# A change to a kernel

A Trainium2 kernel in raw Bass. Each change is traced through the code before it is run; then its result is given, and at the end why.

## The inputs

From the reference program:

~~~python
D_MODEL = 1024
BATCH = 1
SEQ = 1024
DEPTH = 1
HEAD_DIM = 64
N_Q_HEADS = 8
N_KV_HEADS = 2
GROUP = N_Q_HEADS // N_KV_HEADS
ATTN_WIDTH = N_Q_HEADS * HEAD_DIM
KV_WIDTH = N_KV_HEADS * HEAD_DIM
WINDOW = 128
BLOCK = 128
ROPE_THETA = 10000.0
LRU_WIDTH = D_MODEL // 2
LRU_HEADS = 8
LRU_BLOCK = LRU_WIDTH // LRU_HEADS
LRU_C = 8.0
CONV_WIDTH = 4
N_EXPERTS = 32
TOP_K = 4
D_EXPERT = D_MODEL
SWIGLU_LIMIT = 7.0
SWIGLU_ALPHA = 1.702
MOE_CHUNK = 128
NORM_EPS = 1e-6
NEG_INF = -1e30
IN_SPLITS = (ATTN_WIDTH, KV_WIDTH, KV_WIDTH, LRU_WIDTH, LRU_WIDTH, D_MODEL, D_MODEL)
IN_WIDTH = sum(IN_SPLITS)
kernel_name = "hybrid_swa_sink_rglru_moe_block"
_drawn_inputs = setup_inputs
def setup_inputs(seed: int = 0) -> dict:
    key = jax.random.key(seed)
    ks = jax.random.split(key, 24)
    f32 = jnp.float32
    nrm = lambda k, shape, scale: jax.random.normal(k, shape, f32) * scale
    a0 = jax.random.uniform(ks[9], (DEPTH, LRU_WIDTH), f32, 0.9, 0.999)
    s0 = a0 ** (1.0 / LRU_C)
    lru_lambda = jnp.log(s0) - jnp.log1p(-s0)
    return {
        "x": nrm(ks[0], (BATCH, SEQ, D_MODEL), 1.0),
        "positions": jnp.broadcast_to(jnp.arange(SEQ, dtype=jnp.int32), (BATCH, SEQ)),
        "norm_mix_g": 1.0 + nrm(ks[1], (DEPTH, D_MODEL), 0.02),
        "w_in": nrm(ks[2], (DEPTH, D_MODEL, IN_WIDTH), D_MODEL ** -0.5),
        "conv_w": nrm(ks[3], (DEPTH, CONV_WIDTH, LRU_WIDTH), CONV_WIDTH ** -0.5),
        "conv_b": nrm(ks[4], (DEPTH, LRU_WIDTH), 0.01),
        "w_rg": nrm(ks[5], (DEPTH, LRU_HEADS, LRU_BLOCK, LRU_BLOCK), LRU_BLOCK ** -0.5),
        "b_rg": nrm(ks[6], (DEPTH, LRU_WIDTH), 0.01),
        "w_ig": nrm(ks[7], (DEPTH, LRU_HEADS, LRU_BLOCK, LRU_BLOCK), LRU_BLOCK ** -0.5),
        "b_ig": nrm(ks[8], (DEPTH, LRU_WIDTH), 0.01),
        "lru_lambda": lru_lambda,
        "attn_sinks": nrm(ks[10], (DEPTH, N_Q_HEADS), 0.5),
        "w_attn_o": nrm(ks[11], (DEPTH, ATTN_WIDTH, D_MODEL), ATTN_WIDTH ** -0.5),
        "w_lru_o": nrm(ks[12], (DEPTH, LRU_WIDTH, D_MODEL), LRU_WIDTH ** -0.5),
        "w_out": nrm(ks[13], (DEPTH, D_MODEL, D_MODEL), D_MODEL ** -0.5),
        "norm_ffn_g": 1.0 + nrm(ks[14], (DEPTH, D_MODEL), 0.02),
        "w_router": nrm(ks[15], (DEPTH, D_MODEL, N_EXPERTS), D_MODEL ** -0.5),
        "b_router": nrm(ks[16], (DEPTH, N_EXPERTS), 0.01),
        "w_gate_up": nrm(ks[17], (DEPTH, N_EXPERTS, D_MODEL, 2 * D_EXPERT), D_MODEL ** -0.5),
        "b_gate_up": nrm(ks[18], (DEPTH, N_EXPERTS, 2 * D_EXPERT), 0.01),
        "w_down": nrm(ks[19], (DEPTH, N_EXPERTS, D_EXPERT, D_MODEL), D_EXPERT ** -0.5),
        "b_down": nrm(ks[20], (DEPTH, N_EXPERTS, D_MODEL), 0.01),
        "norm_final_g": 1.0 + nrm(ks[21], (D_MODEL,), 0.02),
    }
def setup_inputs(seed=0):
    import zlib
    import numpy as np
    out = dict(_drawn_inputs(seed))
    spreads = {}
    factors = {'b_rg': 22.093,
     'b_ig': 7.015,
     'attn_sinks': 8.0,
     'b_gate_up': 8.0,
     'b_down': 8.0,
     'norm_final_g': 7.556}
    for name, (base, spread) in spreads.items():
        noise = np.random.default_rng([zlib.crc32(name.encode()), seed]).standard_normal(out[name].shape)
        drawn = base * np.exp(spread * noise) if base else spread * noise
        out[name] = __import__('jax').numpy.asarray(drawn.astype(out[name].dtype))
    for name, factor in factors.items():
        out[name] = (out[name] * factor).astype(out[name].dtype)
    return out
~~~

## The kernel

This version passes the check below. Parts that the changes do not touch are left out, as marked.

~~~python
import concourse.bass as bass
from concourse import mybir
from contextlib import ExitStack
import math
SEQ, D = 1024, 1024
P = 128
NT = SEQ // P
KD = D // P
HALF = 512
N_Q, N_KV, HD = 8, 2, 64
GROUP = N_Q // N_KV
QW, KVW, LW = N_Q * HD, N_KV * HD, D // 2
LM = LW // P
CONV = 4
NE, TOPK = 32, 4
MAXS = 2 * NE
NJ = MAXS + 2
NU = 6
SLOTS = 8
TAIL = 32
QUART = P // TAIL
QC = D // QUART
UNIT = KD * HALF
SHIFT = 4
# ... lines 25 to 31 stand in the diff
PER_GATE = (3, 3, 3, 3, 0, 0, 0, 0)
BRANCH = [("x", m, th) for th in range(2) for m in range(LM)]
for q, m in enumerate((0, 2)):
    BRANCH += [("y", q, 0)] + [(g, m_, th) for m_ in (m, m + 1) for g in ("r", "i") for th in range(2)]
BRANCH += [("y", m, 0) for m in (2, 3)] + [("y", m, 1) for m in range(LM)]
IN_ORDER = ("x", "y", "kv", "q")
FAR = 4096
NEG_INF = -1e30
LRU_C = 8.0
LIMIT, ALPHA = 7.0, 1.702
GLU_LIMIT = LIMIT / (1.0 + math.exp(-LIMIT * ALPHA))
EPS = 1e-6
A_COLS = 6528
TWO_PI_PARTS = (6.28125, 0.00193500518798828125, 3.0199159819562e-07)
MAGIC = 12582912.0
def hybrid_decoder_block(nc, x, positions, norm_mix_g, w_in, conv_w, conv_b, w_rg, b_rg, w_ig, b_ig,
                         lru_lambda, attn_sinks, w_attn_o, w_lru_o, w_out, norm_ffn_g, w_router, b_router,
                         w_gate_up, b_gate_up, w_down, b_down, norm_final_g, inv_freq, out):
    f32, bf16, i32, u32 = mybir.dt.float32, mybir.dt.bfloat16, mybir.dt.int32, mybir.dt.uint32
    ALU, ACT = mybir.AluOpType, mybir.ActivationFunctionType
    AX = mybir.AxisListType.X
    ds = bass.ds
# ... lines 54 to 68 left out
    with ctx:
# ... lines 70 to 81 left out
        ring = sb("ring", [P, SLOTS * UNIT])
# ... lines 83 to 90 left out
        w_hi = over("w_hi", [P, NBUF, 2 * HALF], at_ring, 2 * UNIT)
        w_lo = over("w_lo", [P, NBUF, 2 * HALF], at_ring, 3 * UNIT)
# ... lines 93 to 127 left out
        bias3 = region_s[:, 0:1536].bitcast(bf16)
# ... lines 129 to 150 left out
        sgate = [[take(HALF) for _ in range(2)] for _ in range(2)]
# ... lines 152 to 156 left out
        o_hi, o_lo = pieces("o_hi", OBUF, HALF), pieces("o_lo", OBUF, HALF)
        ow_hi = pieces("ow_hi", 2 * GROUP, P)
        bstage = half_slot(4, 2)[:, 0:3 * D]
# ... lines 160 to 171 left out
        gsig = [take(HALF) for _ in range(2)]
        act_rows = [take(HALF) for _ in range(2)]
        glu = [take(HALF) for _ in range(2)]
# ... lines 175 to 225 left out
        psum = ctx.enter_context(nc.psum_tensor("psum", [P, 8 * HALF], f32))
        def bank(n, count=1):
            return psum[:, n * HALF:(n + count) * HALF]
# ... lines 229 to 247 left out
        gate_mm, sgate_done, merged_done = (sem(n) for n in ("gate_mm", "sgate_done", "merged_done"))
# ... lines 249 to 252 left out
        bias_in, bias_done, filled = sem("bias_in"), sem("bias_done"), sem("filled")
# ... lines 254 to 266 left out
        hi_done, lo_done, sub_mm, rows_lo_done, act_lo_done = (
            sem(n) for n in ("hi_done", "lo_done", "sub_mm", "rows_lo_done", "act_lo_done"))
# ... lines 269 to 289 left out
        def _(sp):
# ... lines 291 to 332 left out
            sp.dma_start(wo_sb[0], w_out_v[:, :, 0:HALF]).then_inc(wo_in[0], 16)
            sp.wait_ge(gate_mm, KD * KD)
            sp.dma_start(wo_sb[1], w_out_v[:, :, HALF:D]).then_inc(wo_in[1], 16)
            sp.wait_ge(o_mm, 16 * KD)
            def unit(i, e):
                col = (0, D, HALF, D + HALF, 0, HALF)[i]
                src = wgu_v if i < 4 else wdn_v
                s_ = src[:, e, :, col:col + HALF] if isinstance(e, int) else (
                    src[:, ds(e, 1), :, col:col + HALF].rearrange("p a k n -> p (a k) n"))
# ... lines 342 to 381 left out
        def _(pe):
# ... lines 383 to 396 left out
            def branch(n):
                kind, m, th = BRANCH[n]
                if n >= 4:
                    pe.wait_ge(branch_out, n - 3)
                cols, toks = slice(m * P, (m + 1) * P), slice(th * HALF, (th + 1) * HALF)
                if kind in ("r", "i"):
                    if kind == "r" and th == 0:
# ... lines 404 to 407 left out
                if kind == "x" and m == 0:
                    pe.wait_ge(hT_lo_done, 4 * (th + 1))
                for k in range(KD):
                    if m == 0 and th == 0:
                        pe.wait_ge(in_lo_done, IN_ORDER.index(kind) * KD + k + 1)
                    last = three(bank(4 + n % 4), hi[:, k, cols], lo[:, k, cols], hT_hi[:, k, toks], hT_lo[:, k, toks],
# ... lines 414 to 424 left out
            def project_kv(b, ks):
# ... lines 426 to 428 left out
                toks = slice(b * P, (b + 1) * P)
# ... lines 430 to 436 left out
            def project_q(b, ks):
                if b >= 1 and ks[0] == 0:
                    pe.wait_ge(rope_q_done, b)
                toks = slice(b * P, (b + 1) * P)
# ... lines 441 to 458 left out
            def scores(b):
# ... lines 460 to 465 left out
                for h in range(GROUP):
                    for at_, width, slot_ in keys:
                        for g in range(N_KV):
                            rows = slice(64 * g, 64 * g + 64)
                            c = h * 2 * P + at_ * P
                            last = mm(bank(2 + 2 * g, 2)[:, c:c + width * P], qT[rows, h, :],
                                      kT[rows, slot_ * P:(slot_ + width) * P], start=True, stop=True)
# ... lines 473 to 483 left out
            def values(b):
                pe.wait_ge(pT_done, 2 * b + 2)
                pe.wait_ge(v_done, b + 1)
                if b < NT - 2:
                    pe.wait_ge(score_read, 2 * (b + 1) + 1)
                else:
                    pe.wait_ge(rope_q_done, NT)
                if b == NT - 1:
                    pe.wait_ge(oT_done, NT - 1)
                for kb in range(2):
                    for g in range(N_KV):
                        last = mm(value_bank(b)[64 * g:64 * g + 64, :], vrow[:, (b + kb) % 4, 64 * g:64 * g + 64],
                                  pT[g][:, kb * HALF:(kb + 1) * HALF], start=(kb == 0), stop=(kb == 1))
                last.then_inc(pv_mm, 1)
            def gate_bank(th, q):
                return bank(2 + 2 * th + q)
            def out_bank(th, q):
                return bank((6 + 2 * th + q) % 8)
            def gate_piece(n):
                j, k = n // KD, n % KD
                first, final = k == 0, k == KD - 1
                hi, lo = g_hi[n % 2], g_lo[j % 2][:, k, :]
                if n == 0:
# ... lines 507 to 512 stand in the diff
                    for th in range(2):
                        mm(gate_bank(th, q), hi[:, cols], hT_lo[:, k, th * HALF:(th + 1) * HALF], start=False, stop=False)
                    for th in range(2):
                        last = mm(gate_bank(th, q), lo[:, cols], hT_hi[:, k, th * HALF:(th + 1) * HALF], start=False, stop=final)
                last.then_inc(gate_mm, 1)
            project_kv(0, range(KD))
            project_q(0, range(KD))
            for s in range(1, NT):
                project_q(s, range(0, 4))
                turn_qk(s - 1)
                project_q(s, range(4, 6))
                if s >= 2:
                    turn_prob(s - 2, 0)
                project_q(s, range(6, KD))
                scores(s - 1)
                project_kv(s, range(0, 4))
                if s >= 2:
                    turn_prob(s - 2, 1)
                project_kv(s, range(4, KD))
                if s >= 2:
                    values(s - 2)
# ... lines 534 to 544 left out
            gate_piece(4)
            values(NT - 1)
            for n in range(5, KD):
                gate_piece(n)
            pe.wait_ge(oT_done, NT)
            pe.wait_ge(lru_done, LM)
            def out_pieces(j, lo_, hi_):
                for p_ in range(16 * j + lo_, 16 * j + hi_):
                    r, th = p_ // 2, p_ % 2
                    k, q = r // 2 % GROUP, r % 2
                    if p_ == 0:
                        pe.wait_ge(pT_done, 2 * NT)
                    if p_ == 16 * j and j >= 1:
                        pe.wait_ge(merged_done, 2 * j)
                    pe.wait_ge(o_lo_done, p_ + 1)
                    lo = (wao_lo, wlo_lo)[q][:, k, j * P:(j + 1) * P]
                    three(out_bank(th, q), ow_hi[r % 8], lo, o_hi[p_ % OBUF], o_lo[p_ % OBUF],
                          k == 0, k == GROUP - 1).then_inc(o_mm, 1)
            for j in range(KD):
                if j == KD - 1:
                    out_pieces(j, 0, 16)
                    break
# ... lines 567 to 574 stand in the diff
            pe.wait_ge(merged_done, 2 * KD)
            def router_T(t):
                pe.wait_ge(h2_done, t + 1)
                if t >= 1:
                    pe.wait_ge(h2T_done, 2 * t - 1)
                for k in range(KD):
                    last = tr(bank(4, 2)[:, k * P:(k + 1) * P], h2[t % 2][:, k * P:(k + 1) * P], ident[:])
                last.then_inc(h2T_mm, 1)
            def router_mm(t):
                pe.wait_ge(h2T_done, 2 * t + 1)
                if t >= 1:
                    pe.wait_ge(logit_done, t)
                for k in range(KD):
                    q = k % QUART
                    last = mm(bank(6)[NE * q:NE * (q + 1), 0:P], wrt[:, k, :], h2T[:, k * P:(k + 1) * P],
                              start=(k < QUART), stop=(k >= QUART))
                last.then_inc(logit_mm, 1)
            def router_sum(t):
                pe.wait_ge(h2T_done, 2 * t + 2)
                mm(bank(6)[:, P:P + NE], part, eq[:], start=True, stop=True).then_inc(logit_mm, 1)
            def rank(t):
                pe.wait_ge(mask_done, t + 1)
# ... lines 597 to 602 left out
            for t in range(NT + 3):
                if t < NT:
# ... lines 605 to 607 left out
                    for half in range(2):
                        if half == 1 and t >= 2:
                            router_mm(t - 2)
                        for k in range(KD):
# ... lines 612 to 614 left out
                            right = slice(k * HALF, (k + 1) * HALF)
# ... lines 616 to 631 left out
                        mm(bank(5)[:, 0:2], first_hot[:, s, :], first_row[:, s, :], start=(s == 0), stop=False)
            for s in range(NT):
                last = mm(bank(1)[:, 0:NE], ones_b[:], mask_b[:, s, :], start=(s == 0), stop=(s == NT - 1))
            last.then_inc(count_mm, 1)
            pe.wait_ge(first_built, 2)
            for s in range(NT - 2, NT):
                last = mm(bank(5)[:, 0:2], first_hot[:, s, :], first_row[:, s, :], start=False, stop=(s == NT - 1))
            last.then_inc(count_mm, 1)
            def rows_turn():
                for k in range(KD):
                    last = tr(bank(6, 2)[:, k * P:(k + 1) * P], rows_g[:, k * P:(k + 1) * P], ident[:])
                last.then_inc(rowsT_mm, 1)
            pe.sem_inc(sub_mm, NBUF)
            pe.sem_inc(tgate_mm)
            pe.sem_inc(tup_mm)
            pe.sem_inc(tdown_mm)
            pe.wait_ge(slot_done, NT)
            pe.wait_ge(rows_in, 16)
            rows_turn()
            pe.wait_ge(columns_done, 1)
            for q in range(4):
                last = tr(bank(0)[0:1, q * P:(q + 1) * P], tab_c[:, q:q + 1], ident[:])
# ... lines 654 to 660 stand in the diff
                    _, _, tail, before, more, _, _ = load_step(pe, j)
                    def bias(dst, i, c, width, rows):
                        return mm(dst, sel_cur[0:96, 0:rows], bias3[0:96, BIAS_COL[i] + c:BIAS_COL[i] + c + width],
                                  start=False, stop=True)
                    def piece(n):
                        i, k0 = sub_unit(n)
                        buf = n % NBUF
                        hi, lo = (rows_hi, rows_lo) if i < 4 else (act_hi, act_lo)
                        pe.wait_ge(hi_done, j * SUBS + n + 1)
                        for q in range(2):
                            ks = slice((k0 + q) * P, (k0 + q + 1) * P)
                            wh = w_hi[:, buf, q * HALF:(q + 1) * HALF]
                            mm(bank(i), hi[:, ks], wh, start=(k0 + q == 0), stop=False)
                            mm(bank(i), lo[:, ks], wh, start=False, stop=False)
                        pe.wait_ge(lo_done, j * SUBS + n + 1)
                        for q in range(2):
                            last = mm(bank(i), hi[:, (k0 + q) * P:(k0 + q + 1) * P], w_lo[:, buf, q * HALF:(q + 1) * HALF],
                                      start=False, stop=False)
                        last.then_inc(sub_mm, 1)
                        if k0 + 2 == KD:
                            if i == 0:
                                pe.wait_ge(sel_ready, j + 1)
                            bias(bank(i), i, 0, HALF, P).then_inc(unit_mm[i], 1)
# ... lines 684 to 692 left out
                    for n in range(SUBS):
                        if n in ACT_T:
                            half = ACT_T.index(n)
# ... lines 696 to 734 left out
        def _(act):
# ... lines 736 to 743 left out
            def hT_high(t):
                act.wait_ge(xT_done, t + 1)
                act.activation(hT_hi[:, :, t * P:(t + 1) * P], bank(2 * (t % 2), 2).rearrange("p (k n) -> p k n", k=KD),
                               ACT.Copy).then_inc(hT_hi_done, 1)
            def in_high(dst, src, arrived):
                act.wait_ge(arrived, 16)
                for k in range(KD):
                    act.activation(dst[:, k, :], src[:, k, :], ACT.Copy, scale=gmix[:, k:k + 1]).then_inc(in_hi_done, 1)
            def branch_copy(n):
                kind, m, th = BRANCH[n]
                act.wait_ge(branch_mm, n + 1)
                if kind in ("r", "i"):
                    dst = xr[:, m, 3 + th * HALF:3 + (th + 1) * HALF] if kind == "r" else igate[:, m, th * HALF:(th + 1) * HALF]
                    act.activation(dst, bank(4 + n % 4), ACT.Sigmoid, bias=(brg if kind == "r" else big)[:, m:m + 1]).then_inc(branch_out, 1)
                else:
                    dst = xr[:, m, 3 + th * HALF:3 + (th + 1) * HALF] if kind == "x" else lruT[:, m, th * HALF:(th + 1) * HALF]
                    act.activation(dst, bank(4 + n % 4), ACT.Copy).then_inc(branch_out, 1)
# ... lines 761 to 806 left out
            def gate_high(n):
# ... lines 808 to 812 left out
                act.activation(g_hi[n % 2], g_sb[j % 2][:, k, :], ACT.Copy, scale=gmix[:, k:k + 1]).then_inc(gate_hi, 1)
            def qkT_out(b):
# ... lines 815 to 817 left out
                act.activation(qT, bank(6), ACT.Copy).then_inc(qkT_done, 1)
                act.activation(kT[:, (b + 1) % 4 * P:((b + 1) % 4 + 1) * P], bank(7)[:, 0:P], ACT.Copy).then_inc(qkT_done, 1)
            def pT_out(b, g):
# ... lines 821 to 823 left out
                act.activation(pT[g], bank(6, 2), ACT.Copy).then_inc(pT_done, 1)
# ... lines 825 to 832 left out
            def oT_out(b):
# ... lines 834 to 836 left out
                act.activation(oT[:, :, b * P:(b + 1) * P], value_bank(b).rearrange("p (h q) -> p h q", h=GROUP),
                               ACT.Copy).then_inc(oT_done, 1)
# ... lines 839 to 857 left out
            gate_high(5)
            pT_out(NT - 1, 1)
            oT_out(NT - 1)
            def weight_high(r):
                j, k, q = r // 8, r // 2 % 4, r % 2
                if r < 2:
                    act.wait_ge((wao_in, wlo_in)[q], (32, 16)[q])
                if r >= 8:
                    act.wait_ge(o_mm, 2 * (r - 8) + 2)
                act.activation(ow_hi[r % 8], (wao_sb, wlo_sb)[q][:, k, j * P:(j + 1) * P], ACT.Copy).then_inc(ow_hi_done, 1)
            def out_high(p_):
                r, th = p_ // 2, p_ % 2
                k, q = r // 2 % 4, r % 2
                if p_ == 0:
                    act.wait_ge(oT_done, NT)
                if p_ >= OBUF:
                    act.wait_ge(o_mm, p_ - OBUF + 1)
                act.activation(o_hi[p_ % OBUF], (oT, lruT)[q][:, k, th * HALF:(th + 1) * HALF], ACT.Copy).then_inc(o_hi_done, 1)
            def sigmoids(j):
                act.wait_ge(gate_mm, KD * (j + 1))
                if j >= 1:
                    act.wait_ge(merged_done, 2 * j)
# ... lines 880 to 885 stand in the diff
            for r in range(1, 8):
                weight_high(r)
            for p_ in range(OBUF):
                out_high(p_)
            for j in range(KD):
                last = j == KD - 1
# ... lines 892 to 898 stand in the diff
                    break
                gate_high((j + 1) * KD + 1)
                for p_ in range(4, 7):
                    out_high(16 * j + p_)
                weight_high(8 * (j + 1))
                weight_high(8 * (j + 1) + 1)
                for k in range(2, KD):
                    gate_high((j + 1) * KD + k)
                    if k < 5:
                        for p_ in range(3 * k + 1, 3 * k + 4):
                            out_high(16 * j + p_)
                    weight_high(8 * (j + 1) + k)
                for p_ in range(OBUF):
                    out_high(16 * (j + 1) + p_)
            def h2T_out(t):
                act.wait_ge(h2T_mm, t + 1)
                if t >= 1:
                    act.wait_ge(logit_mm, 2 * t - 1)
                act.activation(h2T, bank(4, 2), ACT.Copy).then_inc(h2T_done, 1)
            def part_out(t):
                act.wait_ge(logit_mm, 2 * t + 1)
                act.activation(part, bank(6)[:, 0:P], ACT.Copy).then_inc(h2T_done, 1)
            def wo_high(q):
# ... lines 922 to 925 left out
                cols = slice((q % 4) * D, (q % 4 + 1) * D)
                act.activation(wo_hi[half][:, cols], wo_sb[half].rearrange("p k n -> p (k n)")[:, cols],
                               ACT.Copy).then_inc(wo_hi_done, 1)
            def merged_high(t):
# ... lines 930 to 933 left out
                act.activation(m_hi[t % 2][:], merged[:, :, t * P:(t + 1) * P], ACT.Copy).then_inc(m_hi_done, 1)
# ... lines 935 to 939 left out
            merged_high(0)
            for q in range(2, 8):
                wo_high(q)
            merged_high(1)
            for t in range(NT):
                if t >= 2:
                    part_out(t - 2)
                act.wait_ge(x2_done, t + 1)
                if t >= 2:
                    act.wait_ge(h2T_mm, t - 1)
                    act.wait_ge(h2_out[t % 2], 16 * (t // 2))
                act.activation(h2[t % 2], xb[t % 2], ACT.Square, accum_out=ssq[:, 1, t:t + 1]).then_inc(ssq_done, 1)
                act.wait_ge(ssq_done, NT + t + 1)
                act.activation(rms[:, 1, t:t + 1], ssq[:, 1, t:t + 1], ACT.Sqrt, bias=eps[:], scale=1.0 / D).then_inc(rms_done, 1)
                if t + 2 < NT:
                    merged_high(t + 2)
                if t >= 1:
                    h2T_out(t - 1)
                if t >= 3:
                    gate_exp(t - 3)
            part_out(NT - 2)
            h2T_out(NT - 1)
# ... lines 962 to 967 stand in the diff
                i, k0 = sub_unit(n)
                if k0 == 0:
                    wait_reg(act, w_arrived[i], j * 16 + 16)
                act.wait_ge(sub_mm, j * SUBS + n + 1)
                act.activation(w_hi[:, n % NBUF, :], place[i][:, k0 * HALF:(k0 + 2) * HALF], ACT.Copy).then_inc(hi_done, 1)
            act.sem_inc(y_done)
            act.sem_inc(ty_done)
            act.activation(ssq[:, 2, 0:1], eps, ACT.Sigmoid)
            for n in range(NBUF):
                high(n, 0)
            act.wait_ge(rowsT_mm, 1)
            rowsT_out()
            act.wait_ge(table_done, 1)
            total = act.value_load(ends[0:1, 0:1], min_val=1, max_val=MAXS)
            with act.Fori(0, MAXS // 2) as pair:
                for u in range(2):
                    j = pair * 2 + u
                    with act.If(j < total):
                        _, _, tail, before, more, _, _ = load_step(act, j)
                        def sigmoid(half):
                            act.wait_ge(unit_mm[2 * half], j + 1)
                            act.activation(gsig[half], bank(2 * half), ACT.Sigmoid, scale=ALPHA).then_inc(gsig_done, 1)
                        def actT_out(half):
                            act.wait_ge(actT_mm, j * 2 + half + 1)
                            act.activation(act_hi[:, half * HALF:(half + 1) * HALF], bank(2 * half), ACT.Copy).then_inc(actT_done, 1)
                        def output(half):
                            act.wait_ge(unit_mm[4 + half], j + 1)
                            act.activation(yrow[u][:, half * HALF:(half + 1) * HALF], bank(4 + half), ACT.Copy,
                                           scale=meta[:, u, 1:2].bitcast(f32)).then_inc(y_done, 1)
                        for n in range(NBUF, SUBS):
                            high(n, j)
                            if n == 8:
                                sigmoid(0)
                            if n == 13:
# ... lines 1002 to 1007 stand in the diff
                                    act.activation(rowsT_tail, bank(7)[:, 0:KD * TAIL], ACT.Copy).then_inc(trowsT_done, 1)
                            if n == 19:
# ... lines 1010 to 1017 stand in the diff
                        with act.If(more > 0):
                            wait_reg(act, rowsT_mm, j + 2)
                            rowsT_out()
                            high(0, j + 1)
                        wait_reg(act, added, j * 16 + 16)
                        output(0)
                        with act.If(more > 0):
                            high(1, j + 1)
                            high(2, j + 1)
                        output(1)
                        with act.If(more > 0):
                            high(3, j + 1)
                        with act.If(tail > 0):
                            wait_reg(act, tdown_mm, before + 2)
                            wait_reg(act, tadded, before * 16 + 16)
                            act.activation(yrow_t, bank(3)[:, QC:2 * QC], ACT.Copy,
                                           scale=meta_t[:, u, 1:2].bitcast(f32)).then_inc(ty_done, 1)
                        act.nop()
            for t in range(NT):
                act.wait_ge(rows_tile_in[t], 32)
                act.activation(fjunk, fin[t], ACT.Square, accum_out=ssq[:, 2, t:t + 1]).then_inc(ssq_done, 1)
# ... lines 1039 to 1041 left out
        def _(pool):
            g = nc.gpsimd
            steps = [0]
            def then(ins):
                steps[0] += 1
                ins.then_inc(pool_step, 1)
                pool.wait_ge(pool_step, steps[0])
# ... lines 1049 to 1094 left out
            for q in range(3):
                g.dma_start(bstage[32 * q:32 * q + 32, 0:2 * D], b_gate_up[0]).then_inc(bias_in, 16)
                g.dma_start(bstage[32 * q:32 * q + 32, 2 * D:3 * D], b_down[0]).then_inc(bias_in, 16)
# ... lines 1098 to 1150 left out
            for half in (slice(0, HALF), slice(HALF, 3 * QC), slice(3 * QC, D)):
# ... lines 1152 to 1193 left out
        def _(dve):
            v = nc.vector
            steps = [0]
            def then(ins):
                steps[0] += 1
                ins.then_inc(dve_step, 1)
                dve.wait_ge(dve_step, steps[0])
# ... lines 1201 to 1207 left out
            def hT_low(t):
                dve.wait_ge(hT_hi_done, t + 1)
                v.tensor_tensor(out=hT_lo[:, :, t * P:(t + 1) * P], in0=bank(2 * (t % 2), 2).rearrange("p (k n) -> p k n", k=KD),
                                in1=hT_hi[:, :, t * P:(t + 1) * P].bitcast(f32), op=ALU.subtract).then_inc(hT_lo_done, 1)
            in_at = [0]
            def in_low(dst, src, hi):
                for k in range(KD):
                    in_at[0] += 1
                    dve.wait_ge(in_hi_done, in_at[0])
                    v.scalar_tensor_tensor(out=dst[:, k, :], in0=src[:, k, :], scalar=gmix[:, k:k + 1], in1=hi[:, k, :].bitcast(f32),
                                           op0=ALU.mult, op1=ALU.subtract).then_inc(in_lo_done, 1)
# ... lines 1219 to 1262 left out
            for dst, quarter in ((sin, 0.0), (cos, 0.25)):
                then(v.tensor_scalar(turn, ang, 1.0 / (2 * 3.141592653589793), quarter, ALU.mult, ALU.add))
                then(v.tensor_scalar(turn, turn, MAGIC, None, ALU.add))
                then(v.tensor_scalar(turn, turn, MAGIC, None, ALU.subtract))
# ... lines 1267 to 1297 left out
            def rope(b, heads, mm_done, rope_done):
# ... lines 1299 to 1308 left out
                then(v.tensor_tensor(out=qk[:, heads, 0:32], in0=pa, in1=pb, op=ALU.subtract))
# ... lines 1310 to 1312 left out
            def rope_q(b):
                rope(b, slice(0, N_Q), q_mm, rope_q_done)
            def rope_kv(b):
                rope(b, slice(N_Q, N_Q + N_KV), kv_mm, rope_k_done)
# ... lines 1317 to 1324 left out
            def score_max(b, g):
                hs = slice(GROUP * g, GROUP * (g + 1))
# ... lines 1327 to 1331 left out
            def normalise(b, g):
                hs = slice(GROUP * g, GROUP * (g + 1))
# ... lines 1334 to 1338 left out
            def gate_low(n):
                j, k = n // KD, n % KD
                dve.wait_ge(gate_hi, n + 1)
                v.scalar_tensor_tensor(out=g_lo[j % 2][:, k, :], in0=g_sb[j % 2][:, k, :], scalar=gmix[:, k:k + 1],
                                       in1=g_hi[n % 2].bitcast(f32), op0=ALU.mult, op1=ALU.subtract).then_inc(gate_lo, 1)
            def wo_low(q):
                half, cols = q // 4, slice((q % 4) * D, (q % 4 + 1) * D)
                dve.wait_ge(wo_hi_done, q + 1)
                v.tensor_tensor(out=wo_lo[half][:, cols], in0=wo_sb[half].rearrange("p k n -> p (k n)")[:, cols],
                                in1=wo_hi[half][:, cols].bitcast(f32), op=ALU.subtract).then_inc(wo_lo_done, 1)
            def weight_low(r):
                j, k, q = r // 8, r // 2 % 4, r % 2
                cols = slice(j * P, (j + 1) * P)
                dve.wait_ge(ow_hi_done, r + 1)
                v.tensor_tensor(out=(wao_lo, wlo_lo)[q][:, k, cols], in0=(wao_sb, wlo_sb)[q][:, k, cols],
                                in1=ow_hi[r % 8].bitcast(f32), op=ALU.subtract)
            def out_low(p_):
                r, th = p_ // 2, p_ % 2
                k, q = r // 2 % 4, r % 2
                dve.wait_ge(o_hi_done, p_ + 1)
                v.tensor_tensor(out=o_lo[p_ % OBUF], in0=(oT, lruT)[q][:, k, th * HALF:(th + 1) * HALF],
                                in1=o_hi[p_ % OBUF].bitcast(f32), op=ALU.subtract).then_inc(o_lo_done, 1)
            def bias_part(j):
                if j == 0:
# ... lines 1363 to 1378 stand in the diff
            lru_out(1)
            for s in range(1, NT + 1):
                b = s - 1
                if s < NT:
                    rope_q(s)
                score_scale(b, 0)
                score_scale(b, 1)
                if s == NT:
                    gate_low(0)
                    gate_low(1)
                score_max(b, 0)
                if s < NT:
                    rope_kv(s)
                score_max(b, 1)
                if s == NT:
                    gate_low(2)
                normalise(b, 0)
                if s == 1:
                    lru_out(2)
                    lru_out(3)
                normalise(b, 1)
            for n in range(3, 6):
                gate_low(n)
            def merge(j, th):
                dve.wait_ge(o_mm, 16 * j + 12 + th + 1)
                dve.wait_ge(sgate_done, 4 * j + 4)
                mg = merged[:, j, th * HALF:(th + 1) * HALF]
                v.tensor_tensor(out=mg, in0=sgate[th][0], in1=bank((6 + 2 * th) % 8), op=ALU.mult)
                dve.wait_ge(o_mm, 16 * j + 14 + th + 1)
                then(v.tensor_tensor(out=sgate[th][1], in0=sgate[th][1], in1=bank((7 + 2 * th) % 8), op=ALU.mult))
                v.tensor_tensor(out=mg, in0=mg, in1=sgate[th][1], op=ALU.add).then_inc(merged_done, 1)
# ... lines 1410 to 1446 left out
            def top(t):
# ... lines 1448 to 1451 left out
                v.tensor_tensor(out=gate4[:, t, :], in0=top_v[:, t, 0:TOPK], in1=bc(top_v[:, t, 0:1], [P, TOPK]),
                                op=ALU.subtract).then_inc(gexp_in, 1)
# ... lines 1454 to 1473 left out
            def first_rows(lo, hi):
                ts = slice(lo, hi)
                n = hi - lo
                v.tensor_reduce(out=first_at[:, ts], in_=slot_f[:, ts, :], axis=AX, op=ALU.min)
                then(v.scalar_tensor_tensor(out=first_w[:, ts, :], in0=slot_f[:, ts, :], scalar=float(SEQ),
                                            in1=entry[:, ts, :, 1].bitcast(f32), op0=ALU.is_lt, op1=ALU.mult))
                v.tensor_reduce(out=first_row[:, ts, 1:2], in_=first_w[:, ts, :], axis=AX, op=ALU.add)
                v.tensor_tensor(out=first_hot[:, ts, :], in0=bc(iota_s[:, None, :], [P, n, P]),
                                in1=bc(first_at[:, ts, None], [P, n, P]), op=ALU.is_equal).then_inc(first_built, 1)
            def merged_low(t):
                dve.wait_ge(m_hi_done, t + 1)
                v.tensor_tensor(out=m_lo[:, :, t * P:(t + 1) * P], in0=merged[:, :, t * P:(t + 1) * P],
                                in1=m_hi[t % 2][:].bitcast(f32), op=ALU.subtract).then_inc(m_lo_done, 1)
            merged_low(0)
            for q in range(2, 8):
                wo_low(q)
            merged_low(1)
            dve.wait_ge(gffn_in, 16)
            for t in range(NT):
                dve.wait_ge(wo_mm, t + 1)
                dve.wait_ge(xb_in[t % 2], 16 * (t // 2 + 1))
                v.tensor_tensor(out=xb[t % 2], in0=bank(2 * (t % 2), 2), in1=xb[t % 2], op=ALU.add).then_inc(x2_done, 1)
                dve.wait_ge(rms_done, NT + t + 1)
                v.reciprocal(rinv[:, 1, t:t + 1], rms[:, 1, t:t + 1]).then_inc(rinv_done, 1)
                dve.wait_ge(rinv_done, NT + t + 1)
                v.scalar_tensor_tensor(out=h2[t % 2], in0=xb[t % 2], scalar=rinv[:, 1, t:t + 1], in1=gffn,
# ... lines 1500 to 1511 stand in the diff
            first_rows(0, NT - 2)
            top(NT - 1)
            place_rows(NT - 2)
            place_rows(NT - 1)
            dve.wait_ge(slot_done, NT)
            first_rows(NT - 2, NT)
            dve.wait_ge(count_mm, 2)
            v.tensor_scalar(meta[:, 0, 0:1], bank(5)[:, 0:1], float(FAR), None, ALU.add)
            v.tensor_copy(meta[:, 0, 1:2].bitcast(f32), bank(5)[:, 1:2]).then_inc(first_meta, 1)
            dve.wait_ge(count_mm, 1)
            then(v.tensor_copy(cnt, bank(1)[:, 0:NE]))
            then(v.memset(nch, 1.0))
            for q in range(1, SEQ // P):
                then(v.scalar_tensor_tensor(out=nch, in0=cnt, scalar=float(P * q + TAIL), in1=nch, op0=ALU.is_gt, op1=ALU.add))
            then(v.memset(cexc, 0.0))
            then(v.tensor_tensor_scan(cinc, nch, cexc, 0.0, ALU.add, ALU.add))
            then(v.tensor_tensor(out=cexc, in0=cinc, in1=nch, op=ALU.subtract))
            p_ = bc(iota_p, [P, NE])
            then(v.tensor_tensor(out=ended, in0=cinc, in1=p_, op=ALU.is_le))
            then(v.tensor_reduce(out=tab_c[:, 0:1], in_=ended, axis=AX, op=ALU.add))
            then(v.tensor_scalar(tab_c[:, 0:1], tab_c[:, 0:1], float(NE - 1), None, ALU.min))
# ... lines 1533 to 1535 left out
            then(v.tensor_tensor(out=tab_c[:, 1:2], in0=iota_p, in1=tab_c[:, 1:2], op=ALU.subtract))
            then(v.tensor_scalar(tab_c[:, 1:2], tab_c[:, 1:2], float(NT - 1), None, ALU.min))
            then(v.tensor_tensor(out=begun, in0=begun, in1=ended, op=ALU.subtract))
# ... lines 1539 to 1545 left out
            then(v.tensor_tensor(out=tab_c[:, 3:4], in0=cinc[:, NE - 1:NE], in1=iota_p, op=ALU.subtract))
# ... lines 1547 to 1550 left out
            later, now = slice(1, NJ), slice(0, MAXS + 1)
            then(v.memset(zero, 0.0))
            then(v.tensor_tensor_scan(upto, short, zero, 0.0, ALU.add, ALU.add))
            then(v.tensor_tensor(out=upto, in0=upto, in1=short, op=ALU.subtract))
# ... lines 1555 to 1566 left out
            def low(n, j):
                i, k0 = sub_unit(n)
                dve.wait_ge(hi_done, j * SUBS + n + 1)
                v.tensor_tensor(out=w_lo[:, n % NBUF, :], in0=place[i][:, k0 * HALF:(k0 + 2) * HALF],
                                in1=w_hi[:, n % NBUF, :].bitcast(f32), op=ALU.subtract).then_inc(lo_done, 1)
            def rows_low():
                v.tensor_tensor(out=rows_lo[:], in0=bank(6, 2), in1=rows_hi[:].bitcast(f32),
                                op=ALU.subtract).then_inc(rows_lo_done, 1)
# ... lines 1575 to 1579 left out
            with dve.Fori(0, MAXS // 2) as pair:
                for u in range(2):
                    j = pair * 2 + u
                    with dve.If(j < total):
# ... lines 1584 to 1594 left out
                            wait_reg(dve, tgsig_done, before + 1)
                            v.tensor_tensor(out=tail_glu, in0=bank(1)[:, 0:QC], in1=tail_sig, op=ALU.mult).then_inc(tglu_step, 1)
                            wait_reg(dve, tup_mm, before + 2)
                            v.tensor_scalar(tail_act, bank(0)[:, 0:QC], LIMIT + 1.0, 1.0 - LIMIT, ALU.min, ALU.max).then_inc(tglu_step, 1)
                            wait_reg(dve, tglu_step, before * 2 + 2)
                            v.scalar_tensor_tensor(out=tail_act, in0=tail_glu, scalar=GLU_LIMIT, in1=tail_act,
                                                   op0=ALU.min, op1=ALU.mult).then_inc(tact_done, 1)
                        def actT_low(half):
                            dve.wait_ge(actT_done, j * 2 + half + 1)
                            v.tensor_tensor(out=act_lo[:, half * HALF:(half + 1) * HALF], in0=bank(2 * half),
                                            in1=act_hi[:, half * HALF:(half + 1) * HALF].bitcast(f32),
                                            op=ALU.subtract).then_inc(act_lo_done, 1)
                        for n in range(NBUF, SUBS):
                            low(n, j)
                            if n == 9:
                                gate_part(0)
                            if n == 11:
                                up_part(0)
                            if n == 13:
                                gate_part(1)
                            if n == 16:
                                actT_low(0)
# ... lines 1617 to 1626 stand in the diff
                            for n in range(NBUF):
                                low(n, j + 1)
                            wait_reg(dve, unit_mm[5], j + 1)
                            wait_reg(dve, tdown_mm, before + tail + 1)
                            selector(e_next)
                        dve.nop()
            for t in range(NT):
                dve.wait_ge(rms_done, 2 * NT + t + 1)
                v.reciprocal(rinv[:, 2, t:t + 1], rms[:, 2, t:t + 1]).then_inc(rinv_done, 1)
                dve.wait_ge(rinv_done, 2 * NT + t + 1)
                v.scalar_tensor_tensor(out=fin[t], in0=fin[t], scalar=rinv[:, 2, t:t + 1], in1=gfin,
                                       op0=ALU.mult, op1=ALU.mult).then_inc(fin_done, 1)
_INS = ["x", "positions", "norm_mix_g", "w_in", "conv_w", "conv_b", "w_rg", "b_rg", "w_ig", "b_ig", "lru_lambda",
        "attn_sinks", "w_attn_o", "w_lru_o", "w_out", "norm_ffn_g", "w_router", "b_router", "w_gate_up", "b_gate_up",
        "w_down", "b_down", "norm_final_g"]
def kernel(**inputs):
    import numpy as _np
    import concourse.bacc as _bacc
    from concourse import mybir as _mybir
    from concourse.bass_utils import run_bass_kernel_spmd as _run
    nc = _bacc.Bacc("TRN2", target_bir_lowering=False, num_devices=1)
    arrays, args = {}, []
# ... lines 1649 to 1661 left out
~~~

## The check

Each version is built for the chip and then run in the instruction-level simulator with its race detector on. The run must end, and the outputs must be finite and agree with the reference within bounds. A version can fail by a data race, a semaphore race, a deadlock, NaN or inf, wrong values, a read of memory that it has not written, or a refusal by the build. The simulator fills memory that was never written with NaN and refuses most reads of bytes that still belong to an earlier tile.

## Change 1, to the kernel above

~~~diff
--- before.py
+++ after.py
@@ -25,7 +25,7 @@
 SUBS = 24
 NBUF = 4
 TAIL_ROWS_AT, TAIL_GU_AT, TAIL_ACT_AT, NEXT_ROWS_AT = 13, 16, 21, 20
-ACT_T = (12, 18)
+ACT_T = (12, 17)
 FILL = 16
 OBUF = 3
 LEAD = 4
@@ -507,6 +507,8 @@
                     pe.wait_ge(score_read, 2 * NT)
                 pe.wait_ge(gate_lo, n + 1)
                 for q in range(2):
+                    if j >= 1 and k == 0:
+                        pe.wait_ge(sgate_done, 4 * j - 2 + 2 * q)
                     cols = slice(q * P, (q + 1) * P)
                     for th in range(2):
                         mm(gate_bank(th, q), hi[:, cols], hT_hi[:, k, th * HALF:(th + 1) * HALF], start=first, stop=False)
@@ -567,8 +569,6 @@
                 out_pieces(j, 0, LEAD)
                 done = LEAD
                 for k in range(KD):
-                    if k == 0:
-                        pe.wait_ge(sgate_done, 4 * (j + 1))
                     gate_piece((j + 1) * KD + k)
                     out_pieces(j, done, done + PER_GATE[k])
                     done += PER_GATE[k]
@@ -654,7 +654,7 @@
             last.then_inc(columns_mm, 1)
             pe.wait_ge(table_done, 1)
             total = pe.value_load(ends[0:1, 0:1], min_val=1, max_val=MAXS)
-            pe.wait_ge(bias_done, 1)
+            pe.wait_ge(bias_done, 3)
             BIAS_COL = (0, D, HALF, D + HALF, 2 * D, 2 * D + HALF)
             with pe.Fori(0, MAXS) as j:
                 with pe.If(j < total):
@@ -880,6 +880,8 @@
                 for q in range(2):
                     for th in range(2):
                         act.activation(sgate[th][q], bank(2 + 2 * th + q), ACT.Sigmoid).then_inc(sgate_done, 1)
+                        if q == 0 and th == 0:
+                            out_high(16 * j + 3)
             gate_high(6)
             weight_high(0)
             gate_high(7)
@@ -892,7 +894,6 @@
                 if not last:
                     gate_high((j + 1) * KD)
                 sigmoids(j)
-                out_high(16 * j + 3)
                 if last:
                     for p_ in range(4, 16):
                         out_high(16 * j + p_)
@@ -962,6 +963,8 @@
             part_out(NT - 1)
             for t in range(NT - 3, NT):
                 gate_exp(t)
+            act.wait_ge(bias_done, 2)
+            act.activation(bias3[64:96, :], bstage[64:96, :], ACT.Copy).then_inc(bias_done, 1)
             def rowsT_out():
                 act.activation(rows_hi[:], bank(6, 2), ACT.Copy).then_inc(rowsT_done, 1)
             def high(n, j):
@@ -1002,6 +1005,8 @@
                                 sigmoid(1)
                             if n == 16:
                                 actT_out(0)
+                            if n == 19:
+                                actT_out(1)
                             if n == 17:
                                 with act.If(tail > 0):
                                     wait_reg(act, trowsT_mm, before + 1)
@@ -1010,8 +1015,6 @@
                                 with act.If(tail > 0):
                                     wait_reg(act, tgate_mm, before + 2)
                                     act.activation(tail_sig, bank(1)[:, 0:QC], ACT.Sigmoid, scale=ALPHA).then_inc(tgsig_done, 1)
-                            if n == 20:
-                                actT_out(1)
                         with act.If(tail > 0):
                             wait_reg(act, tactT_mm, before + 1)
                             act.activation(actT_tail, bank(3)[:, 0:2 * P], ACT.Copy).then_inc(tactT_done, 1)
@@ -1363,16 +1366,16 @@
                     dve.wait_ge(bias_in, 96)
                     then(v.tensor_scalar(bstage[0:96, D:2 * D], bstage[0:96, D:2 * D], 1.0, None, ALU.add))
                     then(v.tensor_copy(bias3[0:96, :], bstage[0:96, :]))
-                if j == 1:
-                    then(v.tensor_tensor(out=bstage[0:96, :], in0=bstage[0:96, :], in1=bias3[0:96, :], op=ALU.subtract))
-                if j == 2:
-                    v.tensor_copy(bias3[32:64, :], bstage[32:64, :])
-                    then(v.tensor_copy(bias3[64:96, :], bstage[64:96, :]))
-                if j == 3:
-                    then(v.tensor_tensor(out=bstage[64:96, :], in0=bstage[64:96, :], in1=bias3[64:96, :], op=ALU.subtract))
-                if j == 4:
-                    v.tensor_copy(bias3[64:96, :], bstage[64:96, :]).then_inc(bias_done, 1)
-                    dve.wait_ge(bias_done, 1)
+                if j in (1, 2):
+                    cols = slice(3 * HALF * (j - 1), 3 * HALF * j)
+                    then(v.tensor_tensor(out=bstage[0:96, cols], in0=bstage[0:96, cols], in1=bias3[0:96, cols], op=ALU.subtract))
+                if j in (3, 4):
+                    rows = slice(32 * (j - 2), 32 * (j - 1))
+                    then(v.tensor_copy(bias3[rows, :], bstage[rows, :]))
+                if j in (5, 6):
+                    cols = slice(3 * HALF * (j - 5), 3 * HALF * (j - 4))
+                    v.tensor_tensor(out=bstage[64:96, cols], in0=bstage[64:96, cols], in1=bias3[64:96, cols],
+                                    op=ALU.subtract).then_inc(bias_done, 1)
             rope_kv(0)
             rope_q(0)
             lru_out(0)
@@ -1500,12 +1503,12 @@
                                        op0=ALU.mult, op1=ALU.mult).then_inc(h2_done, 1)
                 if t + 2 < NT:
                     merged_low(t + 2)
-                if 1 <= t <= 5:
-                    bias_part(t - 1)
                 if t >= 2:
                     top(t - 2)
                 if t >= 3:
                     place_rows(t - 3)
+                if t >= 1:
+                    bias_part(t - 1)
             top(NT - 2)
             place_rows(NT - 3)
             v.tensor_scalar(first_row[:, :, 0], iota_t[:], iota_p, float(-FAR), ALU.add, ALU.add)
@@ -1617,10 +1620,9 @@
                             if n == 17:
                                 up_part(1)
                             if n == 19:
+                                actT_low(1)
                                 with dve.If(tail > 0):
                                     tail_glu_part()
-                            if n == 20:
-                                actT_low(1)
                         with dve.If(more > 0):
                             dve.wait_ge(rowsT_done, j + 2)
                             rows_low()
~~~

### Trace

**Step 1. The hunks in order.**
- `ACT_T` becomes (12, 17): PE transposes activation half 1 (bank 2) one sub-piece earlier.
- `gate_piece` gains per-`q` waits on `sgate_done` (banks 2 to 5); the wait for `4 * (j + 1)` before the piece is removed.
- PE waits `bias_done` 3 instead of 1.
- `sigmoids(j)` now holds `out_high(16 * j + 3)` after its first activation; the later call is removed.
- ACT gains `wait_ge(bias_done, 2)` and a copy `bstage[64:96]` to `bias3[64:96]`.
- ACT `actT_out(1)` and DVE `actT_low(1)` move from n = 20 to n = 19, each before the tail work there.
- `bias_part` is split into seven parts, called for t = 1..7 after `top` and `place_rows`. The DVE wait on `bias_done` is gone.

**Step 2. Per-bank gate waits.** `sigmoids(j)` loops q outside and th inside, over `bank(2 + 2 * th + q)`. The reads are banks 2, 4, 3, 5, with counts 4j+1 to 4j+4. For the gate pieces of group j = 1, q = 0 waits for 2 and writes banks 2 and 4; q = 1 waits for 4 and writes 3 and 5. At j = 7 the thresholds are 26 and 28, and group 6 gives 25 to 28. All increments come from ACT, whose queue is strict FIFO, and sit on the activations themselves. The Trainium skill's PSUM page forbids two engines on one bank and quadrant at once. While ACT reads 3 or 5, PE's gate pieces write only 2 and 4, so the banks differ. The removed wait carried 4j for the same j, and q = 1 still reaches it before pieces k ≥ 1.

**Step 3. Can `out_high(16j+3)` inside the sigmoids deadlock?** It waits for `o_mm >= 16j + 1`. PE gives that in `out_pieces(j, 0, LEAD)`, ahead of gate group j+1.
- j = 0: piece 0 needs `pT_done` 16, `oT_done`, `lru_done` and `o_lo_done` 1. `out_high(0)` ran before the loop.
- j = 3: piece 48 needs `merged_done` 6 and `o_lo_done` 49. `sigmoids(3)` has already passed `merged_done` 6, and `out_high(48)` was issued at the end of trip 2.
- j = 7: piece 112 needs `merged_done` 14, and the following range starts at 4, so piece 115 is produced once.

DVE's order here is partly left out. `merge(j, ...)` needs `o_mm` 16j+13, so it cannot sit ahead of the low part of piece 16j or 16j+3 even in the older version. No remaining sigmoid of the group is needed by piece 16j. The slot is (16j+3) % 3 = 16j % 3, the slot of piece 16j, which the `o_mm` wait frees. No cycle is formed.

**Step 4. The bias arithmetic.** `3 * HALF` is 1536, so columns 0:1536 and 1536:3072 cover the 3072 columns of `bstage` and of `bias3` (1536 words as bf16).
- Part 0 adds 1 to columns D:2D and rounds all 96 rows.
- Parts 1 and 2 subtract the high part, each followed by a `then` wait.
- Part 3 gives rows 32:64 and part 4 rows 64:96, both the middle part.
- Parts 5 and 6 subtract the middle part from rows 64:96.
- ACT rounds that remainder into rows 64:96.

The result is high, middle and low parts in the three row groups, as before. t = 1..7 calls parts 0..6, so none is missed. The in-place operands share a start partition (0 or 64), and 32-row accesses start at 32 or 64. Everything is in SBUF, so a bf16 output is legal.

**Step 5. Do parts 5 and 6 race?** Part 5 lacks `then`, and part 6 touches other columns. Both read `bias3[64:96]`, finished by part 4's `then`. Both carry `bias_done`, so ACT's wait for 2 covers both reads and both `bstage` writes. ACT then overwrites `bias3` and raises the count to 3, which PE awaits before its loop. ACT's own increment follows its wait, so only DVE can satisfy 2; PE needs all three. The thresholds are unambiguous.

**Step 6. Who reuses `bstage`?** It is `half_slot(4, 2)[:, 0:3 * D]`. The definition is left out. The slice of 3072 from a count of two suggests halves of 2048, hence ring slot 2, which is `w_hi` (at `2 * UNIT`, 4096 wide). `w_hi` is written by ACT's `high(0, 0)`, queued after the new copy on ACT. Could that write overtake the copy's read? ACT is strict FIFO, a Sigmoid lies between, and DVE's use has ended by the `bias_done` 2 wait. If the bytes belong to another slot, the guarding DMA wait is among left-out SP or Pool lines; a hidden wait for `bias_done` 1 would now be early, but none is printed.

**Step 7. The removed DVE wait.** `dve.wait_ge(bias_done, 1)` made DVE itself wait for its last bias copy. PE and ACT now wait on the semaphore directly. No printed DVE line after part 6 reads `bias3` or `bstage`. The last `top(7)` and ACT's `gate_exp(7)` need no bias result, so ACT reaches its wait and DVE has already issued part 6.

**Step 8. Transpose at n = 17.** The turn's own wait is left out; its data comes from DVE `up_part(1)`, issued after `low(17, j)`. That needs ACT `high(17)`, which waits `sub_mm >= 24j + 18`. With the four initial increments this means 14 pieces, 0..13, and PE has issued 0..16. ACT before it passes `actT_out(0)` at 16, fed by PE's turn at 12. In unit order, unit 3 ends with piece 15. The exact `sub_unit` mapping is left out.

**Step 9. Consumers at n = 19.** ACT `high(19)` needs pieces 0..15, so PE standing at 17 blocks nothing. `actT_out(1)` waits `actT_mm` 2j+2 from the turn at 17. DVE `actT_low(1)` waits `actT_done` 2j+2. Both then do the tail: `tail_sig` waits on `tgate_mm`, from PE's tail place at 16, or later if PE needs the new activations; `tactT` follows at 21. ACT's actT copy does not depend on the tail work at 19. With j = 0 the thresholds are 2 and 2; in a middle trip j = 10 they are 22 and 22; half 0 supplies the odd counts in order on both engines.

**Step 10. Bank 2 and `act_hi` reuse.** Bank 2's gate values are consumed before `up_part(1)` finishes, since the product uses them. Printed tail work uses banks 0, 1, 3 and 7. Writing half 1 of `act_hi` at 19 is safe against the previous step: `high(19)` requires pieces of this j, later on PE's queue than every piece of the previous step.

**Step 11. Forecast.** No fault follows from the printed lines. The riskiest new access is ACT's read of `bstage[64:96]` and overwrite of `bias3[64:96]`; `act.wait_ge(bias_done, 2)` closes it against DVE, and `pe.wait_ge(bias_done, 3)` closes it for PE. The remaining doubt is a left-out wait on `bias_done` or on the slot's reuse. The version is expected to pass.

Verdict before the run: it passes the check (chance of passing: 87 in 100).

### Result

The version failed with a data race.

~~~text
RaceCondition: Single-core race (core 0)
WRITE(w_hi_49) without proper synchronization with prior op READ(ring) which is Activation instruction #573, but this WRITE is only synchronized with Activation instructions through #572.
Prior Instruction I-5264 : ACT Activation wait:S[bias_done]>=2 out=[dt.bfloat16@region_s_set+524288:[[8192, 32], [1, 3072]]] in=[dt.float32@ring_set+2105344:[[32768, 32], [1, 3072]], 0, 1, 0] func=ActivationFunctionType.Copy  update:S[bias_done]++1
Current Instruction I-5271 : ACT Activation wait:S[sub_mm]>=1 out=[dt.float32r@w_hi_49_set:[[4096, 128], [1, 1024]]] in=[dt.float32@ring_set+16384:[[32768, 128], [1, 1024]], 0, 1, 0] func=ActivationFunctionType.Copy  update:S[hi_done]++1
~~~

## Trying a fix

The prior READ(ring), I-5264, Activation instruction #573, is the copy that change 1 added: it waits `bias_done` 2, reads `bstage[64:96, :]` and raises `bias_done`. Ring offset 2105344 is 64 * 32768 + 8192, hence `2 * UNIT`, where `w_hi` begins. The current write, I-5271, is `high(0, 0)`; its `sub_mm` 1 comes from PE's early `sem_inc`, so it is ordered only through #572. Step 6 relied on ACT's queue order, which does not order this read's completion before the write. The 3072 columns also overlap buffers 1 and 2. A repair must make ACT observe the copy's own increment before `high(0, 0)`. One wait for 3 after the copy covers every buffer; PE's wait for 3 does not order ACT. DVE writes `w_lo` at `3 * UNIT`, outside `bstage`.

~~~diff
--- before.py
+++ after.py
@@ -966,4 +966,5 @@
             act.wait_ge(bias_done, 2)
             act.activation(bias3[64:96, :], bstage[64:96, :], ACT.Copy).then_inc(bias_done, 1)
+            act.wait_ge(bias_done, 3)
             def rowsT_out():
                 act.activation(rows_hi[:], bank(6, 2), ACT.Copy).then_inc(rowsT_done, 1)
~~~

The count 3 is the two DVE subtractions plus the copy, so passing the wait means that the read of `bstage` has completed before any `high` writes `w_hi`. No cycle arises: the copy needs only DVE's two increments, and nothing later raises `bias_done`. The remaining risk is a second fault hidden until now, mainly the earlier transpose at 17 and the copies at 19, whose left-out waits cannot be checked. Chance of passing: 88 in 100.

The patched version passed the check.

The run confirms that one wait for 3 orders the copy's read before the `w_hi` writes; the patched version was not run on a chip. The patch cures the fault. It makes ACT's next instructions wait for that copy and keeps every part of the change. The try's "must" is too strict: PE could instead have waited for `bias_done` 3 ahead of `pe.sem_inc(sub_mm, NBUF)`, and the `sub_mm` wait of `high(0, 0)` would then carry the copy's completion. "Nothing later raises `bias_done`" holds for the printed lines alone. No run tested the other hunks alone, so none is proven singly.

## Why change 1 failed

The checker counts an ACT access as finished for a later ACT instruction only when a wait or an explicit drain covers it. Before the change, DVE used `bstage` last and waited on its own copy; ACT then likely learned of it through `gexp_in`, whose wait is left out.

Chip harm is unclear. The Trainium skill's ScalarE page lets back-to-back ACTIVATEs overlap; its VectorE page measures stale reads after writes, whereas this is a write after a read.

The trace in hindsight. Step 6 went wrong. It asked whether the `w_hi` write could "overtake the copy's read" and closed on "ACT is strict FIFO, a Sigmoid lies between". It had located the overlap correctly, at ring slot 2, but did not look for a wait that covers the copy.

The printed code shows the needed habit. ACT waits on its own result with `act.wait_ge(ssq_done, NT + t + 1)` after the `Square`, and the DVE and Pool `then` helpers do the same. Step 7 noted that `dve.wait_ge(bias_done, 1)` was gone, but checked only DVE's readers and the direct waits of PE and ACT. It did not ask what carries the completion of the new last reader, which is on ACT.

Step 11 repeated the error: it named the right copy as riskiest but closed it only against DVE and PE, not against ACT's own next write.

To carry over. When a change adds or moves the last read of a buffer, list the next write of the same bytes, the same engine's included, and find the wait, the writer's own or one carried through another engine, that covers that read's completion.
